# A change to a kernel

A Trainium2 kernel in raw Bass. Each change is traced through the code before it is run; then its result is given, and at the end why.

## The inputs

From the reference program:

~~~python
D_MODEL = 1024
BATCH = 1
SEQ = 512
DEPTH = 2
DEC_BATCH = 1
DEC_SEQ = 1024
PAST_LEN = 128
HEAD_DIM = 64
GRID_W = 64
Q_BLOCK = 128
ROT_DIM = HEAD_DIM // 4
ROPE_THETA = 500000.0
AXIAL_THETA = 10000.0
A_PATTERNS = ((128, 1), (512, 4), (2048, 16))
A_HEADS_PER_GROUP = 4
A_GROUPS = len(A_PATTERNS)
A_WIDTH = A_GROUPS * A_HEADS_PER_GROUP * HEAD_DIM
A_OUT = A_HEADS_PER_GROUP * HEAD_DIM
B_Q_HEADS = 12
B_KV_HEADS = 4
B_Q_WIDTH = B_Q_HEADS * HEAD_DIM
B_KV_WIDTH = B_KV_HEADS * HEAD_DIM
AB_IN = 3 * A_WIDTH + B_Q_WIDTH + 2 * B_KV_WIDTH
AB_OUT = A_OUT + B_Q_WIDTH
C_Q_HEADS = 16
C_KV_HEADS = 4
C_RADIUS = 128
C_Q_WIDTH = C_Q_HEADS * HEAD_DIM
C_KV_WIDTH = C_KV_HEADS * HEAD_DIM
C_IN = C_Q_WIDTH + 2 * C_KV_WIDTH
N_EXPERTS = 16
EXPERT_FF = 1024
CAPACITY_FACTOR = 2
N_EVEN = (DEPTH + 1) // 2
N_ODD = DEPTH // 2
NEG_INF = -1e30
EPS = 1e-6
kernel_name = "hybrid_dilated_axial_sink_ec_encoder"
_drawn_inputs = setup_inputs
def setup_inputs(seed: int = 0) -> dict:
    key = jax.random.key(seed)
    ks = jax.random.split(key, 20)
    f32 = jnp.float32
    def nrm(k, shape, scale):
        return jax.random.normal(k, shape, f32) * scale
    def gain(k, shape):
        return 1.0 + 0.05 * jax.random.normal(k, shape, f32)
    return {
        "x_prompt": nrm(ks[0], (BATCH, SEQ, D_MODEL), 1.0),
        "x_sample": nrm(ks[1], (DEC_BATCH, DEC_SEQ, D_MODEL), 1.0),
        "norm_mix": gain(ks[2], (DEPTH, D_MODEL)),
        "norm_ffn": gain(ks[3], (DEPTH, D_MODEL)),
        "w_in_ab": nrm(ks[4], (N_EVEN, D_MODEL, AB_IN), D_MODEL ** -0.5),
        "qn_a": gain(ks[5], (N_EVEN, A_GROUPS, HEAD_DIM)),
        "kn_a": gain(ks[6], (N_EVEN, A_GROUPS, HEAD_DIM)),
        "qn_b": gain(ks[7], (N_EVEN, HEAD_DIM)),
        "kn_b": gain(ks[8], (N_EVEN, HEAD_DIM)),
        "w_out_ab": nrm(ks[9], (N_EVEN, AB_OUT, D_MODEL), AB_OUT ** -0.5),
        "w_in_c": nrm(ks[10], (N_ODD, D_MODEL, C_IN), D_MODEL ** -0.5),
        "qn_c": gain(ks[11], (N_ODD, HEAD_DIM)),
        "kn_c": gain(ks[12], (N_ODD, HEAD_DIM)),
        "sink_c": nrm(ks[13], (N_ODD, C_Q_HEADS), 0.5),
        "w_out_c": nrm(ks[14], (N_ODD, C_Q_WIDTH, D_MODEL), C_Q_WIDTH ** -0.5),
        "w_router": nrm(ks[15], (DEPTH, D_MODEL, N_EXPERTS), D_MODEL ** -0.5),
        "w_gate": nrm(ks[16], (DEPTH, N_EXPERTS, D_MODEL, EXPERT_FF), D_MODEL ** -0.5),
        "w_up": nrm(ks[17], (DEPTH, N_EXPERTS, D_MODEL, EXPERT_FF), D_MODEL ** -0.5),
        "w_down": nrm(ks[18], (DEPTH, N_EXPERTS, EXPERT_FF, D_MODEL), EXPERT_FF ** -0.5),
    }
def setup_inputs(seed=0):
    import zlib
    import numpy as np
    out = dict(_drawn_inputs(seed))
    spreads = {}
    factors = {'norm_mix': 2.91,
     'qn_a': 5.127,
     'kn_a': 5.827,
     'qn_b': 5.88,
     'kn_b': 5.768,
     'qn_c': 5.93,
     'kn_c': 6.644,
     'sink_c': 8.0}
    for name, (base, spread) in spreads.items():
        noise = np.random.default_rng([zlib.crc32(name.encode()), seed]).standard_normal(out[name].shape)
        drawn = base * np.exp(spread * noise) if base else spread * noise
        out[name] = __import__('jax').numpy.asarray(drawn.astype(out[name].dtype))
    for name, factor in factors.items():
        out[name] = (out[name] * factor).astype(out[name].dtype)
    return out
~~~

## The kernel

This version passes the check below. Parts that the changes do not touch are left out, as marked.

~~~python
from contextlib import ExitStack
import numpy as np
import concourse.bass as bass
from concourse import mybir
F32 = mybir.dt.float32
F32R = mybir.dt.float32r
U32 = mybir.dt.uint32
ALU = mybir.AluOpType
ACT = mybir.ActivationFunctionType
AX = mybir.AxisListType
P = 128
SEQ, DEC_SEQ = 512, 1024
TOK = SEQ + DEC_SEQ
NT = TOK // P
PT = SEQ // P
D = 1024
KD = D // P
HD = 64
# ... lines 19 to 22 left out
CAP_P, CAP_S = 2 * SEQ // NE, 2 * DEC_SEQ // NE
CAP = CAP_P + CAP_S
EPS = 1e-6
SCALE = HD ** -0.5
REC = HD + 2
BLK = 4
# ... lines 29 to 31 left out
    tiles = []
# ... lines 33 to 41 left out
    part = []
    for kind in ("a1", "a4", "a16"):
        c, s = angles(positions(kind), HD // 4, 500000.0)
        part.append(np.stack([np.concatenate([c, c], -1), np.concatenate([-s, s], -1)], 2))
    part = np.stack(part).transpose(2, 0, 1, 3, 4)
# ... lines 47 to 59 left out
class Phase:
    def __init__(self, nc, state):
        self.nc, self.state = nc, state
        self.mem, self.sems, self.names = ExitStack(), ExitStack(), []
        state["n"] += 1
    def sb(self, name, shape, dt=F32):
        return self.mem.enter_context(self.nc.sbuf_tensor(f"{name}_{self.state['n']}", shape, dt))
    def psum(self, name, shape):
        return self.mem.enter_context(self.nc.psum_tensor(f"{name}_{self.state['n']}", shape, F32))
    def sem(self, name):
        s = self.sems.enter_context(self.nc.semaphore(f"{name}_{self.state['n']}"))
        self.names.append(s)
        return s
    def pool_dma_sem(self, name):
        return self.state["kept"].enter_context(self.nc.semaphore(f"{name}_{self.state['n']}"))
# ... lines 75 to 83 left out
    def __init__(self, eng, sem, base=0):
        self.eng, self.sem, self.base, self.n = eng, sem, base, 0
    def link(self, ins):
        ins.then_inc(self.sem, 1)
        self.n += 1
        self.eng.wait_ge(self.sem, self.base + self.n)
def wait_alone(eng, sem, value, tally):
    eng.wait_ge(sem, value)
    eng.sem_inc(tally, 1)
def spread(ap, axis, n):
    ap = ap.unsqueeze(axis)
    shape = list(ap.shape)
    shape[axis] = n
    return ap.broadcast_to(shape)
# ... lines 98 to 103 left out
    for _ in range(n):
        pe.matmul(bank, ident, ident, start=True, stop=True)
# ... lines 106 to 135 left out
    return first, last - first, base + (first - t + 1) * P
def token_rows(rows, t, kind):
    g = t >= PT
# ... lines 139 to 145 stand in the diff
    def __init__(self, steps, turns, fresh, have, follows, split_out=()):
        self.have, self.follows, self.split_out = have, follows, split_out
        self.kinds = [st["kind"] for st in steps for _ in range(turns)]
        self.N, self.nq = len(self.kinds), steps[0]["nq"]
        self.total, self.dense = self.N * NT, self.kinds[0] == "b"
        self.units, self.groups = [], []
        for i, kind in enumerate(self.kinds):
# ... lines 153 to 164 left out
        self.norms = [(i, t) for i in range(self.N) if fresh[i] for t in range(NT)]
        self.norm_of = {(i, t): n for n, (i, t) in enumerate(self.norms)}
        self.events = self.dense_order() if self.dense else self.banded_order()
        self.count_batches()
    def unit(self, i, heads, new_group):
        segs = [(h, t) + keys(self.kinds[i], t) for h, t in heads]
# ... lines 171 to 191 left out
        pairs, events, started = self.nq // 2, [], bool(self.norm_of.get((0, 0)) == 0)
# ... lines 193 to 219 left out
    def dense_order(self):
# ... lines 221 to 225 left out
            tiles = [("P", i * NT + t) for t in range(PT + 2 if i == 0 else PT, NT)]
# ... lines 227 to 245 left out
        events = [("N", 0, 0), ("N", 0, 1), ("W", 0), ("W", 1), ("N", 1, 0), ("N", 1, 1), ("W", 2), ("W", 3)]
        turned, since = -1, {}
        def turn_up_to(n):
            nonlocal turned
            while turned < n:
# ... lines 251 to 262 stand in the diff
                if turned + 1 in since and since[turned + 1] >= 1:
# ... lines 264 to 277 stand in the diff
        for u, (_, _, batches, _) in enumerate(self.units):
            for k, blocks in enumerate(batches):
                m = self.batch0[-1] + k
# ... lines 281 to 284 left out
                for s in spots:
                    last_in[s] = m
# ... lines 287 to 293 stand in the diff
                for k in range(len(self.units[e[1]][2])):
                    self.room["R", e[1], k] = len(self.rooms)
# ... lines 296 to 302 stand in the diff
    ph = Phase(nc, state)
    hTh, hTl = hT
    rt, em = roots[:, :, :, 0], roots[:, :, :, 1]
    squaring = name != "a"
    NS = len(steps)
    nq, nkv = steps[0]["nq"], steps[0]["nkv"]
    turns = steps[0]["w"].shape[0] - 1
    nh = nq + nkv
    NC = (nq + 2 * nkv) * HD
    dense, raw_out = name == "b", name == "a"
    KC = 512 if dense else 3 * P
    W = 64 if dense else 16
    S1, R1 = (2, 16) if dense else (1, 8)
    OC = REC if raw_out else HD
    N = turns * NS
    total = N * NT
    KW = KD // WQ
    pairs, single = nq // 2, nq % 2
# ... lines 321 to 327 stand in the diff
    fresh = [(order_of[i - 1] if i else None if name != "a" else 0) != order_of[i] for i in range(N)]
    have = WQ if loaded else 0
    skip = WQ if split else 0
    work = Work(steps, turns, fresh, skip, follow is not None, w_out["split"] if w_out else ())
    units, groups, events, batch0 = work.units, work.groups, work.events, work.batch0
    UT = len(units)
    wh, wl, raw, ident, ring0 = ring["high"], ring["low"], ring["raw"], ring["ident"], ring["first"]
    own = N * WQ
# ... lines 336 to 344 stand in the diff
    ss = ph.sb("ss", [P, 2, nh])
    ms = ph.sb("ms", [P, 2, nh])
# ... lines 347 to 359 stand in the diff
    rden = ph.sb("rden", [P, 4, SG])
    osb = ph.sb("osb", [P, OR, nq, OC])
    if masks is not None:
        MW = masks.shape[1]
        maskf = ph.sb("maskf", [P, MW])
# ... lines 365 to 370 left out
    psS = ph.psum("psS", [P, 2, 1024])
    psT = ph.psum("psT", [P, 2, 512])
    psP = ph.psum("psP", [P, 512])
    psO = ph.psum("psO", [P, 512])
    const_in, ident_in, gn_in = ph.sem("const_in"), ph.sem("ident_in"), ph.sem("gn_in")
    w_in = [ph.sem(f"w_in{x}") for x in range(RING)]
    x_in = [ph.sem(f"x_in{x}") for x in range(XH)]
    x_turned, x_high, x_low = ph.sem("x_turned"), ph.sem("x_high"), ph.sem("x_low")
    x_squared, rt_ready = ph.sem("x_squared"), ph.sem("rt_ready")
    w_high, w_split = ph.sem("w_high"), ph.sem("w_split")
    projected, evacuated, squared = ph.sem("projected"), ph.sem("evacuated"), ph.sem("squared")
    summed, gained, crossed = ph.sem("summed"), ph.sem("gained"), ph.sem("crossed")
    rstd_ready, normed, turned = ph.sem("rstd_ready"), ph.sem("normed"), ph.sem("turned")
    high_out, low_out = ph.sem("high_out"), ph.sem("low_out")
    scored, max_ready, exp_done = ph.sem("scored"), ph.sem("max_ready"), ph.sem("exp_done")
    p_turned, pT_dve, pT_act = ph.sem("p_turned"), ph.sem("pT_dve"), ph.sem("pT_act")
    pv_done, o_done, stored = ph.sem("pv_done"), ph.sem("o_done"), [ph.sem(f"stored{x}") for x in range(OR)]
# ... lines 388 to 395 stand in the diff
    def cols(q):
        return follow["cols"] if q >= own else NC
    def spot_of(q):
        return (ring0 + q) % RING
    def weights(q):
        if q >= own:
# ... lines 402 to 407 stand in the diff
        return slice(p % NT * P, (p % NT + 1) * P)
    def room_of(*key):
        return psT[:, work.room[key] % 2]
    def tile_done(g):
        i, segs = units[groups[g][-1]][0:2]
        return [i * NT + s[1] for s in segs if s[0] == nq - 1] if dense else [i * NT + segs[0][1]]
    with nc.Block() as block:
        @block.sync
        def _(sp):
            halves = 2 * len(work.norms)
            def load_x(x):
                if x >= halves:
                    return
                i, t = work.norms[x // 2]
# ... lines 422 to 428 stand in the diff
                if q >= RING:
                    i, quarter = divmod(q - RING, WQ)
                    sp.wait_ge(projected, 2 * (i * NT + NT - 1) + quarter // 2 + 1)
                sp.dma_start(raw_quarter(q), weights(q)).then_inc(w_in[(q - have) % RING], 16)
            def reorder_roots():
                sp.dma_start(roots_out.rearrange("(t p) x -> p t x", p=P), roots[:, 0]).then_inc(roots_stored, 16)
                sp.wait_ge(roots_stored, 16)
                for s, st in enumerate(steps[1:], 1):
                    for first, n in ((0, SEQ), (SEQ, DEC_SEQ)):
                        stride = STRIDES[st["kind"]][first > 0]
                        rows = roots_out[first:first + n].rearrange("(u p r) x -> p r u x", p=P, r=stride)
                        at = roots[:, s, first // P:(first + n) // P].rearrange("p (r u) x -> p r u x", r=stride)
                        sp.dma_start(at, rows).then_inc(roots_in, 16)
# ... lines 442 to 448 stand in the diff
                    sp.dma_start(sinks[:, :], sink).then_inc(mask_in, 16)
            if name == "b":
                sp.dma_start(ident, identity).then_inc(ident_in, 16)
# ... lines 452 to 475 left out
            for e in events:
                if e[0] == "N" and 2 * e[1] + e[2] >= early:
                    load_x(2 * e[1] + e[2] + XH)
# ... lines 479 to 485 stand in the diff
                        sp.dma_start(steps[s]["out"](turn, t), osb[:, p % OR].rearrange("p h c -> p (h c)"))\
                          .then_inc(stored[p % OR], 16)
                    if w_out is not None and e[1] == total - 4:
                        sp.wait_ge(projected, 2 * total)
                        for n in range(2):
                            if not raw_out:
                                p = total - NT + PT + n
                                sp.wait_ge(stored[p % OR], 16 * (p // OR + 1))
# ... lines 494 to 500 left out
        def _(pool):
# ... lines 502 to 504 left out
            def token_root(n):
                i, t = work.norms[n]
                b, at = n % 2, (slice(None), order_of[i], slice(t, t + 1))
                wait_alone(pool, x_squared, 2 * n + 2, tally)
# ... lines 509 to 513 left out
            def head_roots(p):
                b = p % 2
                s, _, t = place(p)
                wait_alone(pool, evacuated, p + 1, tally)
                if p >= 2:
                    wait_alone(pool, normed, p - 1, tally)
# ... lines 520 to 531 stand in the diff
                                              ALU.mult, ALU.add))
                pool.tensor_tensor(rstd[:, b, :], ms[:, b, :], half[:, :], ALU.pow).then_inc(rstd_ready, 1)
            first = True
            for e in events:
                if squaring and e[0] == "N" and e[2] == 1:
                    token_root(e[1])
# ... lines 538 to 543 stand in the diff
        def _(act):
            def weight_high(q):
                if q < have:
                    act.wait_ge(loaded[q], 16)
                else:
                    act.wait_ge(w_in[(q - have) % RING], 16 * ((q - have) // RING) + 16)
                for k in range(KW):
                    ins = act.mul(wh[:, spot_of(q), k, 0:cols(q)], raw_quarter(q)[:, k], gn[:, q % WQ * KW + k:q % WQ * KW + k + 1])
                ins.then_inc(w_high, 1)
            def x_square(n, h):
# ... lines 554 to 560 stand in the diff
                         room_of("N", n, h).rearrange("p (k c) -> p k c", c=P)).then_inc(x_high, 1)
            def evacuate(p):
                b, (s, _, t) = p % 2, place(p)
                if p >= 2:
                    act.wait_ge(gained, p - 1)
                if squaring:
                    act.wait_ge(rt_ready, work.norm_of[0, t] + 1)
                elif p % (NT * turns) == 0 and s:
# ... lines 569 to 575 stand in the diff
                    act.wait_ge(turned, p - 1)
                act.activation(xn[:, p % 2, 0:nh * HD], xr[:, p % 2, :], ACT.Square).then_inc(squared, 1)
            def high(p):
                ps = room_of("T", p)
                act.wait_ge(turned, p + 1)
                act.copy(qT[:, 0:2 * pairs, tile_cols(p)].rearrange("p (a b) c -> p a b c", b=2),
                         spread(ps[:, 0:pairs * P].rearrange("p (a c) -> p a c", c=P), 2, 2))
                if single:
                    act.copy(qT[0:HD, nq - 1, tile_cols(p)], ps[0:HD, pairs * P:pairs * P + P])
                act.copy(kT[:, :, 0, tile_cols(p)], ps[:, kblk:TC].rearrange("p (h c) -> p h c", c=P)).then_inc(high_out, 1)
            def exponentials(u):
                g = work.group_of[u]
                off = sum(len(units[x][1]) for x in groups[g] if x < u)
                segs = units[u][1]
                act.wait_ge(max_ready, u + 1)
# ... lines 591 to 601 stand in the diff
                ins.then_inc(exp_done, 1)
            def copy_turned(u, k):
                act.wait_ge(p_turned, batch0[u] + k + 1)
# ... lines 605 to 611 stand in the diff
                while given < n:
                    exponentials(given)
                    given += 1
            def squares():
                while to_square:
                    x_square(*to_square.pop(0))
            for e in events:
                if e[0] == "N":
                    x_high_part(e[1], e[2])
                    if squaring:
                        to_square.append(e[1:])
                    if e[1] == 0 and not dense:
                        squares()
# ... lines 625 to 639 stand in the diff
                    if e[2] == 1:
                        evacuate(e[1])
                        square(e[1])
# ... lines 643 to 645 left out
                if e[0] == "OH":
                    act.wait_ge(w_out["loaded"][e[1]], 16)
                    act.copy(oh[:, e[1] * KW:(e[1] + 1) * KW, :], ring["w_out"][:, e[1]]).then_inc(out_high, 1)
# ... lines 649 to 654 left out
        def _(dve):
# ... lines 656 to 664 left out
            def weight_low(q):
                dve.wait_ge(w_high, q - skip + 1)
                for k in range(KW):
                    ins = dve.scalar_tensor_tensor(wl[:, spot_of(q), k, 0:cols(q)], raw_quarter(q)[:, k],
# ... lines 669 to 671 left out
            def x_low_part(n, h):
                dve.wait_ge(x_high, 2 * n + h + 1)
                ks, tc = slice(h * KD // 2, (h + 1) * KD // 2), tile_cols(work.norms[n][1])
                dve.tensor_tensor(hTl[:, ks, tc], room_of("N", n, h).rearrange("p (k c) -> p k c", c=P),
                                  hTh[:, ks, tc].bitcast(F32), ALU.subtract).then_inc(x_low, 1)
            def total_of(p):
                b = p % 2
                dve.wait_ge(squared, p + 1)
                if p >= 2:
                    dve.wait_ge(rstd_ready, p - 1)
                dve.tensor_reduce(ss[:, b, :], xn[:, b, 0:nh * HD].rearrange("p (h c) -> p h c", c=HD), AX.X, ALU.add)\
                   .then_inc(summed, 1)
            def rotate(p):
# ... lines 685 to 694 stand in the diff
                if p >= 2:
                    dve.wait_ge(turned, p - 1)
                x = xg[:, b, :].rearrange("p (h c) -> p h c", c=HD)
# ... lines 698 to 704 left out
            def low(p):
                ps, tc = room_of("T", p), tile_cols(p)
# ... lines 707 to 711 left out
                dve.tensor_tensor(kT[:, :, 1, tc], ps[:, kblk:TC].rearrange("p (h c) -> p h c", c=P),
                                  kT[:, :, 0, tc].bitcast(F32), ALU.subtract).then_inc(low_out, 1)
            def maximum(u):
                g = work.group_of[u]
                i, segs = units[u][0:2]
                ns, w = len(segs), segs[0][3] * P
# ... lines 718 to 732 stand in the diff
                else:
                    h0 = i % turns * nq + segs[0][0]
                    chain.link(dve.scalar_tensor_tensor(nbias[:, r, hs], nmax[:, r, hs], -SCALE, nsink[:, h0:h0 + 2],
                                                        ALU.mult, ALU.min))
                    dve.tensor_tensor(sbias[:, r, hs], nbias[:, r, hs], sinks[:, h0:h0 + 2], ALU.add).then_inc(max_ready, 1)
            def output(g):
                i, segs = units[groups[g][-1]][0:2]
                r, ns = g % 4, sum(len(units[u][1]) for u in groups[g])
                h, t = units[groups[g][0]][1][0][0:2]
                dve.wait_ge(exp_done, groups[g][-1] + 1)
                dd = den
                if sink is not None:
                    chain.link(dve.tensor_tensor(den2[:, r, :], den[:, r, :], esink[:, r, :], ALU.add))
                    dd = den2
# ... lines 747 to 756 stand in the diff
                    out = osb[:, p % OR]
                    dve.tensor_copy(out[:, :, 0:HD], o)
# ... lines 759 to 767 stand in the diff
                nonlocal stage
                while stage < x:
                    (total_of, rotate, scale)[stage](tile)
                    stage += 1
            def copies(u):
                for k in range(len(units[u][2])):
                    if not work.by_act(u, k):
                        dve.wait_ge(p_turned, batch0[u] + k + 1)
                        if work.before[u, k] >= 0:
                            dve.wait_ge(pv_done, work.before[u, k] + 1)
                        (slot, at), w = work.spot(u, k), len(units[u][2][k]) * P
                        dve.tensor_copy(pT[:, slot, at:at + w], room_of("R", u, k)[:, 0:w]).then_inc(pT_dve, 1)
# ... lines 780 to 795 stand in the diff
                    if not dense:
                        tile_up_to(3)
                if e[0] == "P" and e[2] == 1:
# ... lines 799 to 801 left out
                    tile, stage = e[1], 0
                    if not dense:
# ... lines 804 to 813 stand in the diff
                    dve.tensor_tensor(ol[:, ks, :], ring["w_out"][:, e[1]], oh[:, ks, :].bitcast(F32), ALU.subtract)
        @block.tensor
        def _(pe):
# ... lines 817 to 822 stand in the diff
                if r >= 2:
                    kind, n, *k = work.rooms[r - 2]
                    if kind == "T":
# ... lines 826 to 831 stand in the diff
                x = 2 * n + h
# ... lines 833 to 839 stand in the diff
                if half == 0 and p:
                    pe.wait_ge(evacuated, p)
# ... lines 842 to 851 left out
            def turn(p):
                b, ps = p % 2, room_of("T", p)
# ... lines 854 to 884 left out
            def weigh(g):
                if g:
                    pe.wait_ge(o_done, g)
                off = 0
                for u in groups[g]:
                    segs = units[u][1]
                    for k, blocks in enumerate(units[u][2]):
                        copied(u, k)
                        slot, at = work.spot(u, k)
                        for x, (c, j) in enumerate(blocks):
                            h, t, k0, nk, mask = segs[c]
                            kv = min(h, nkv - 1)
                            ins = pe.matmul(psO[:, (off + c) * HD:(off + c + 1) * HD],
                                            pT[:, slot, at + x * P:at + (x + 1) * P],
# ... lines 899 to 904 stand in the diff
            for e in events:
                if e[0] == "N":
# ... lines 907 to 912 left out
                    turn(e[1])
                if e[0] == "S":
# ... lines 915 to 922 stand in the diff
AFF_ROWS = 112
EARLY = 8
# ... lines 925 to 930 left out
def output_phase(nc, state, o_parts, arec, x_rows, gain, gain_col, w_router, ring, w_out, y_rows, h_rows, lists):
    ph = Phase(nc, state)
    aff, best, at = lists
    KW = KD // WQ
    ph.sb("room", [P, 3 * KD * D + 2 * D])
    wraw, ident, wh, wl, ob = ring["w_out"], ring["ident"], ring["out_high"], ring["out_low"], ring["out_rows"]
# ... lines 937 to 942 left out
    xb = ph.sb("xb", [P, 2, D])
# ... lines 944 to 964 left out
    const_in, w_split, high_w = ph.sem("const_in"), ph.sem("w_split"), ph.sem("high_w")
    o_in, x_in = [ph.sem("o_in0"), ph.sem("o_in1")], [ph.sem("x_in0"), ph.sem("x_in1")]
    merge_max, merge_exp, merged = ph.sem("merge_max"), ph.sem("merge_exp"), ph.sem("merged")
    turned, oh_out, ol_out = ph.sem("turned"), ph.sem("oh_out"), ph.sem("ol_out")
    multiplied, y_ready, squared = ph.sem("multiplied"), ph.sem("y_ready"), ph.sem("squared")
# ... lines 970 to 974 left out
    choice_order, tally, gained = ph.sem("choice_order"), ph.sem("tally"), ph.sem("gained")
# ... lines 976 to 983 left out
    tiles = lambda rows: rows.rearrange("(t p) d -> t p d", p=P)
# ... lines 985 to 1275 left out
        self.aff, self.best, self.at = lists
# ... lines 1277 to 1279 left out
        self.ps, self.ident, self.idx, self.gate = ps, ident, idx, gate
        self.order, self.found, self.turned = ph.sem("topk_order"), ph.sem("found"), ph.sem("topk_turned")
        self.chosen = ph.sem("chosen")
    def vector(self, dve):
        best, at, atf, aff = self.best, self.at, self.atf, self.aff
        back, backf, cols, late, n = self.back, self.backf, self.cols, self.late, AFF_ROWS
        first, second = slice(64, 64 + NE), slice(96, 96 + NE)
        chain = Chain(dve, self.order)
# ... lines 1288 to 1309 left out
        for k, rows in enumerate((self.best, self.atf, self.back, self.backf)):
# ... lines 1311 to 1316 left out
    ph = Phase(nc, state)
# ... lines 1318 to 1320 left out
    N = len(chunks)
# ... lines 1322 to 1333 left out
    cs, cp = ph.sb("cs", [P, D]), ph.sb("cp", [CAP_P, D])
# ... lines 1335 to 1350 left out
    pool_order, tally = ph.sem("pool_order"), ph.sem("tally")
# ... lines 1352 to 1620 left out
def encoder(nc, a, stop=99):
# ... lines 1622 to 1631 left out
    with ExitStack() as ctx:
        state = {"n": 0, "old": [], "stack": None, "kept": ctx}
        idx = ctx.enter_context(nc.sbuf_tensor("idx", [P, 64], U32))
        gate = ctx.enter_context(nc.sbuf_tensor("gate", [P, 64], F32))
        roots = ctx.enter_context(nc.sbuf_tensor("roots", [P, 3, NT, 2], F32))
        roots_out = dram("roots_out", (TOK, 2))
        ident = ctx.enter_context(nc.sbuf_tensor("ident", [P, P], F32))
        low_at = -(-nc.sbuf_base // 32) * 32
        low = ctx.enter_context(nc.sbuf_tensor("ring_low", [P, RING, KD // WQ, NC_MAX], F32R))
# ... lines 1641 to 1658 left out
        def moe(layer, o_parts, rec, loaded, x_in, follow=()):
            with nc.sbuf_tensor(f"aff{layer}", [AFF_ROWS, SEQ], F32) as aff, \
                    nc.sbuf_tensor(f"best{layer}", [AFF_ROWS, CAP_S], F32) as best, \
# ... lines 1662 to 1706 left out
    def gains(q, k, nq, nkv=1):
        return rows(np.concatenate([q] * nq + [k] * nkv))
    part, axial = rope_tables()
# ... lines 1710 to 1731 left out
~~~

## The check

Each version is built for the chip and then run in the instruction-level simulator with its race detector on. The run must end, and the outputs must be finite and agree with the reference within bounds. A version can fail by a data race, a semaphore race, a deadlock, NaN or inf, wrong values, a read of memory that it has not written, or a refusal by the build. The simulator fills memory that was never written with NaN and refuses most reads of bytes that still belong to an earlier tile.

## Change 1, to the kernel above

~~~diff
--- before.py
+++ after.py
@@ -139,7 +139,7 @@
     stride, first, n, u = STRIDES[kind][g], SEQ * g, (SEQ, DEC_SEQ)[g], t - PT * g
     r, part = divmod(u, n // stride // P)
     return rows[first:first + n].rearrange("(i r) c -> r i c", r=stride)[r, part * P:(part + 1) * P]
-RING, LAG, HELD = 6, 5, 4
+RING, LAG, HELD, SLOTS = 6, 5, 4, 3
 NC_MAX = 6 * HD
 LEAST = -3.0e38
 class Work:
@@ -251,12 +251,15 @@
                 turned += 1
                 events.append(("T", turned))
         for kind, n in plan:
+            if kind == "U" and n:
+                events += [("R", n), ("V", n - 1, 1)]
+            elif kind == "U":
+                events.append(("R", n))
             if kind == "P":
                 turn_up_to(n - 2)
                 events.extend(self.projection(n, self.norm_of.get((0, n + 2)) if n < NT else None))
                 since[n] = 0
             elif kind == "U":
-                events.append(("R", n))
                 if n + 2 < len(self.units):
                     turn_up_to(self.units[n + 2][3])
                     events.append(("S", n + 2))
@@ -264,14 +267,16 @@
                     turn_up_to(turned + 1)
                 for p in since:
                     since[p] += 1
-                events.append(("V", n))
+                if n:
+                    events.append(("O", n - 1))
+                events.append(("V", n, 0))
             else:
                 if kind == "S":
                     turn_up_to(self.units[n][3])
                 events.append((kind, n))
-        return events
+        return events + [("V", len(self.units) - 1, 1), ("O", len(self.units) - 1)]
     def by_act(self, u, k):
-        return k == 0 or (self.dense and u % 2 == 1)
+        return k == 0
     def count_batches(self):
         self.batch0, self.copies, n_act, n_dve = [0], [], 0, 0
         last_in, self.before = {}, {}
@@ -287,7 +292,7 @@
             self.batch0.append(self.batch0[-1] + len(batches))
         self.rooms, self.room = [], {}
         for e in self.events:
-            if e[0] in "TN":
+            if e[0] in "TNO":
                 self.room[e] = len(self.rooms)
                 self.rooms.append(e)
             if e[0] == "R":
@@ -296,7 +301,7 @@
                     self.rooms.append(("R", e[1], k))
     def spot(self, u, k):
         if self.dense:
-            return (self.batch0[u] + k) % 2, 0
+            return (self.batch0[u] + k) % SLOTS, 0
         return u % (self.nq // 2), self.units[u][2][k][0][0] * 3 * P
 def attention_phase(nc, state, name, steps, hT, roots, x_rows, norm_gain, identity, masks, mask0, table, roots_out, sink=None,
                     ring=None, loaded=None, split=False, follow=None, w_out=None):
@@ -321,7 +326,7 @@
     kblk = (pairs + single) * P
     TC = kblk + nkv * P
     OR = 4 if dense else 2
-    XH = {"b": 4, "a": 2, "c": 3}[name]
+    XH = {"b": 3, "a": 2, "c": 3}[name]
     HC = D // 2
     SG = 2 if dense else nq
     order_of = [st["order"] for st in steps for _ in range(turns)]
@@ -336,9 +341,10 @@
     oh, ol = ring["out_high"], ring["out_low"]
     gn = ph.sb("gn", [P, KD])
     gains = ph.sb("gains", [P, NS, nh * HD])
-    rope = ph.sb("rope", [P, NS, NT, 2, W])
+    rope = ph.sb("rope", [P, NT + 1, 3 * R1] if dense else [P, NS, NT, 2, W])
     half = ph.sb("half", [P, nh])
-    xb = ph.sb("xb", [P, XH, HC])
+    if not dense:
+        xb = ph.sb("xb", [P, XH, HC])
     ssx = ph.sb("ssx", [P, 2, 2])
     mx = ph.sb("mx", [P, 2])
     xr = ph.sb("xr", [P, 2, nh * HD])
@@ -347,13 +353,23 @@
     rstd = ph.sb("rstd", [P, 2, nh])
     xg = ph.sb("xg", [P, 2, nh * HD])
     qx = ph.sb("qx", [P, 2, nh, W])
-    qc = ph.sb("qc", [P, nh, W])
+    if not dense:
+        qc = ph.sb("qc", [P, nh, W])
     xn = ph.sb("xn", [P, 2, (nq + 2 * nkv) * HD])
+    qT_at = -(-nc.sbuf_base // 32) * 32
     qT = ph.sb("qT", [P, nq, TOK], F32R)
+    if dense:
+        x_places = [nc.alloc_sbuf_tensor_at(f"xb{x}_{state['n']}", [P, HC], F32, offset=qT_at + 4 * (x * TOK + TOK - HC))
+                    for x in range(XH)]
     kT = ph.sb("kT", [P, nkv, 2, TOK], F32R)
-    V = ph.sb("V", [P, NT, nkv * HD])
+    V = ph.sb("V", [P, NT, 2 * HD], F32R) if dense else ph.sb("V", [P, NT, nkv * HD])
     prob = ph.sb("prob", [P, 2, 2 * KC])
-    pT = ph.sb("pT", [P, 2, BLK * P]) if dense else ph.sb("pT", [P, nq // 2, 2 * KC])
+    if dense:
+        pT = ph.sb("pT", [P, SLOTS, BLK, 2, P], F32R)
+        v32 = ph.sb("v32", [P, 2, HD])
+        oT = ph.sb("oT", [P, 2, 2 * P])
+    else:
+        pT = ph.sb("pT", [P, nq // 2, 2 * KC])
     nmax = ph.sb("nmax", [P, 4, SG])
     nbias = ph.sb("nbias", [P, 4, SG])
     den = ph.sb("den", [P, 4, SG])
@@ -388,8 +404,10 @@
     dve_order, pool_order, sink_ready = ph.sem("dve_order"), ph.sem("pool_order"), ph.sem("sink_ready")
     half_ready, tally = ph.sem("half_ready"), ph.sem("tally")
     out_high = ph.sem("out_high")
+    v_split, o_summed, o_turned = ph.sem("v_split"), ph.sem("o_summed"), ph.sem("o_turned")
+    o_added, rden_ready = ph.sem("o_added"), ph.sem("rden_ready")
     mask_in, roots_stored, roots_in = ph.sem("mask_in"), ph.sem("roots_stored"), ph.sem("roots_in")
-    NCONST, NMASK = 1 + NS, (masks is not None) + (sink is not None)
+    NCONST, NMASK = (4 if dense else 1) + NS, (masks is not None) + (sink is not None)
     def place(p):
         i, t = divmod(p, NT)
         return i // turns, i % turns, t
@@ -402,6 +420,10 @@
             return follow["w"].rearrange("p (q k c) -> q p k c", q=WQ, c=cols(q))[q - own]
         i = q // WQ
         return steps[i // turns]["w"][i % turns].rearrange("p (q k c) -> q p k c", q=WQ, c=NC)[q % WQ]
+    def x_half(x):
+        return x_places[x % XH][:, :] if dense else xb[:, x % XH]
+    def o_half(u, c):
+        return psO[:, c * 2 * P:c * 2 * P + 2 * P] if len(units[u][1]) > 1 else psO[:, u % 2 * 2 * P:u % 2 * 2 * P + 2 * P]
     def raw_quarter(q):
         return raw[:, spot_of(q), :, 0:cols(q)]
     def tile_cols(p):
@@ -422,7 +444,7 @@
                 if x >= XH:
                     sp.wait_ge(x_squared if squaring else x_turned, x - XH + 1)
                 rows = token_rows(x_rows, t, work.kinds[i])
-                sp.dma_start(xb[:, x % XH], rows[:, x % 2 * HC:(x % 2 + 1) * HC]).then_inc(x_in[x % XH], 16)
+                sp.dma_start(x_half(x), rows[:, x % 2 * HC:(x % 2 + 1) * HC]).then_inc(x_in[x % XH], 16)
             def load_w(q):
                 if q >= own + WQ * (follow is not None):
                     return
@@ -442,7 +464,12 @@
             def load_constants():
                 for s, st in enumerate(steps):
                     sp.dma_start(gains[:, s, :], st["gain"]).then_inc(const_in, 16)
-                sp.dma_start(rope[:, :, :, :, :], table).then_inc(const_in, 16)
+                if dense:
+                    for tiles, at, c in ((slice(0, NT), slice(0, NT), 0), (slice(0, 1), slice(NT, NT + 1), 2 * R1)):
+                        sp.dma_start(rope[:, at, 0:R1], table[:, 0, tiles, 0, c:c + R1]).then_inc(const_in, 16)
+                        sp.dma_start(rope[:, at, R1:3 * R1], table[:, 0, tiles, 1, c:c + 2 * R1]).then_inc(const_in, 16)
+                else:
+                    sp.dma_start(rope[:, :, :, :, :], table).then_inc(const_in, 16)
                 if masks is not None:
                     sp.dma_start(maskf[:, :], masks).then_inc(mask_in, 16)
                 if sink is not None:
@@ -479,7 +506,7 @@
                 if e[0] == "P" and e[1] % NT == NT - 1:
                     for quarter in (0, 1):
                         load_w(e[1] // NT * WQ + RING + 2 * e[2] + quarter)
-                if e[0] == "V":
+                if e[0] == ("O" if dense else "V"):
                     for p in tile_done(e[1]):
                         s, turn, t = place(p)
                         sp.wait_ge(o_done, e[1] + 1)
@@ -520,12 +547,19 @@
                 pool.tensor_tensor(xg[:, b, :], xr[:, b, :], gains[:, s, :], ALU.mult).then_inc(gained, 1)
                 pool.wait_ge(gained, p + 1)
                 x = xg[:, b, :].rearrange("p (h c) -> p h c", c=HD)
-                sn = rope[:, s, t, 1, :]
+                if dense:
+                    pool.tensor_tensor(V[:, t, HD:], v32[:, b, :], V[:, t, 0:HD].bitcast(F32), ALU.subtract).then_inc(v_split, 1)
                 for a in range(S1):
                     for f in range(2):
                         c0, c1 = (2 * a + f) * R1, (2 * a + 1 - f) * R1
-                        ins = pool.tensor_tensor(qx[:, b, :, c0:c0 + R1], x[:, :, c1:c1 + R1],
-                                                 spread(sn[:, c0:c0 + R1], 1, nh), ALU.mult)
+                        sn = rope[:, NT if a else t, (1 + f) * R1:(2 + f) * R1] if dense else rope[:, s, t, 1, c0:c0 + R1]
+                        ins = pool.tensor_tensor(qx[:, b, :, c0:c0 + R1], x[:, :, c1:c1 + R1], spread(sn, 1, nh), ALU.mult)
+                if dense:
+                    wait_alone(pool, squared, p + 1, tally)
+                    turned_x = xr[:, b, :].rearrange("p (h c) -> p h c", c=HD)
+                    for c0 in range(0, HD, R1):
+                        cs = rope[:, NT if c0 >= 2 * R1 else t, 0:R1]
+                        ins = pool.tensor_tensor(turned_x[:, :, c0:c0 + R1], x[:, :, c0:c0 + R1], spread(cs, 1, nh), ALU.mult)
                 ins.then_inc(crossed, 1)
                 wait_alone(pool, summed, p + 1, tally)
                 chain.link(pool.tensor_scalar(ms[:, b, :], ss[:, b, :], 1.0 / HD, em[:, steps[s]["order"], t:t + 1],
@@ -538,6 +572,8 @@
                 if e[0] == "P" and e[2] == 1:
                     if first:
                         pool.wait_ge(const_in, 16 * NCONST)
+                        if dense:
+                            chain.link(pool.tensor_scalar(gains[:, 0, 0:nq * HD], gains[:, 0, 0:nq * HD], SCALE, None, ALU.mult))
                         first = False
                     head_roots(e[1])
         @block.scalar
@@ -554,7 +590,7 @@
                 x = 2 * n + h
                 if n >= 2:
                     act.wait_ge(rt_ready, n - 1)
-                act.activation(xb[:, x % XH], xb[:, x % XH], ACT.Square, accum_out=ssx[:, n % 2, h:h + 1]).then_inc(x_squared, 1)
+                act.activation(x_half(x), x_half(x), ACT.Square, accum_out=ssx[:, n % 2, h:h + 1]).then_inc(x_squared, 1)
             def x_high_part(n, h):
                 act.wait_ge(x_turned, 2 * n + h + 1)
                 act.copy(hTh[:, h * KD // 2:(h + 1) * KD // 2, tile_cols(work.norms[n][1])],
@@ -569,7 +605,11 @@
                     act.wait_ge(roots_in, 32 * s)
                 act.wait_ge(projected, 2 * p + 2)
                 act.copy(xr[:, b, :], psP[:, 0:nh * HD])
-                act.mul(V[:, t, :], psP[:, nh * HD:NC], rt[:, steps[s]["order"], t:t + 1]).then_inc(evacuated, 1)
+                if dense:
+                    if p >= 2:
+                        act.wait_ge(v_split, p - 1)
+                    act.mul(v32[:, b, :], psP[:, nh * HD:NC], rt[:, 0, t:t + 1])
+                act.mul(V[:, t, 0:nkv * HD], psP[:, nh * HD:NC], rt[:, steps[s]["order"], t:t + 1]).then_inc(evacuated, 1)
             def square(p):
                 act.wait_ge(evacuated, p + 1)
                 if p >= 2:
@@ -591,11 +631,11 @@
                 if u >= 2:
                     act.wait_ge(p_turned, batch0[u - 1])
                 if g >= 4:
-                    act.wait_ge(o_done, g - 3)
+                    act.wait_ge(rden_ready if dense else o_done, g - 3)
                 for c, (h, t, k0, nk, mask) in enumerate(segs):
                     x = off + c
                     ins = act.activation(prob[:, u % 2, c * KC:c * KC + nk * P], psS[:, u % 2, c * 512:c * 512 + nk * P],
-                                         ACT.Exp, bias=nbias[:, g % 4, x:x + 1], scale=SCALE,
+                                         ACT.Exp, bias=nbias[:, g % 4, x:x + 1], scale=1.0 if dense else SCALE,
                                          accum_out=den[:, g % 4, x:x + 1])
                 if sink is not None and u == groups[g][-1]:
                     ins = act.activation(esink[:, g % 4, :], sbias[:, g % 4, :], ACT.Exp)
@@ -605,7 +645,18 @@
                 if work.before[u, k] >= 0:
                     act.wait_ge(pv_done, work.before[u, k] + 1)
                 (slot, at), w = work.spot(u, k), len(units[u][2][k]) * P
-                act.copy(pT[:, slot, at:at + w], room_of("R", u, k)[:, 0:w]).then_inc(pT_act, 1)
+                if dense:
+                    act.copy(pT[:, slot, :, 0, :], room_of("R", u, k).rearrange("p (x c) -> p x c", c=P)).then_inc(pT_act, 1)
+                else:
+                    act.copy(pT[:, slot, at:at + w], room_of("R", u, k)[:, 0:w]).then_inc(pT_act, 1)
+            def divide(u):
+                segs = units[u][1]
+                act.wait_ge(rden_ready, u + 1)
+                act.wait_ge(o_added, u + 1)
+                for c, (h, t, *_) in enumerate(segs):
+                    out = osb[:, (units[u][0] * NT + t) % OR, h]
+                    ins = act.mul(out, out, rden[:, u % 4, c:c + 1])
+                ins.then_inc(o_done, 1)
             scored_units, given, to_square = 0, 0, []
             def exponentials_up_to(n):
                 nonlocal given
@@ -625,15 +676,19 @@
                 if e[0] == "R":
                     exponentials_up_to(e[1] + 1)
                     for k in range(len(units[e[1]][2])):
-                        if work.by_act(e[1], k):
+                        if dense or work.by_act(e[1], k):
                             copy_turned(e[1], k)
                     exponentials_up_to(scored_units)
                 if e[0] == "S":
                     scored_units = e[1] + 1
                 if e[0] == "T":
+                    if dense:
+                        squares()
                     high(e[1])
                     if not dense:
                         exponentials_up_to(scored_units)
+                if e[0] == "O":
+                    divide(e[1])
                 if e[0] == "P":
                     exponentials_up_to(scored_units - dense)
                     squares()
@@ -685,10 +740,14 @@
                 b = p % 2
                 s, _, t = place(p)
                 x = xg[:, b, :].rearrange("p (h c) -> p h c", c=HD)
-                dve.wait_ge(gained, p + 1)
-                chain.link(dve.tensor_tensor(qc[:, :, :], x[:, :, 0:W], spread(rope[:, s, t, 0, :], 1, nh), ALU.mult))
+                if dense:
+                    part = xr[:, b, :].rearrange("p (h c) -> p h c", c=HD)
+                else:
+                    part = qc[:, :, :]
+                    dve.wait_ge(gained, p + 1)
+                    chain.link(dve.tensor_tensor(part, x[:, :, 0:W], spread(rope[:, s, t, 0, :], 1, nh), ALU.mult))
                 dve.wait_ge(crossed, p + 1)
-                chain.link(dve.tensor_tensor(x[:, :, 0:W], qc[:, :, :], qx[:, b, :, :], ALU.add))
+                chain.link(dve.tensor_tensor(x[:, :, 0:W], part, qx[:, b, :, :], ALU.add))
             def scale(p):
                 b = p % 2
                 dve.wait_ge(rstd_ready, p + 1)
@@ -718,15 +777,15 @@
                 off = sum(len(units[x][1]) for x in groups[g] if x < u)
                 r, hs = g % 4, slice(off, off + ns)
                 dve.wait_ge(scored, u + 1)
-                if masks is None:
-                    ins = dve.tensor_reduce(nmax[:, r, hs], psS[:, u % 2, :].rearrange("p (c k) -> p c k", c=ns)[:, :, 0:w],
-                                            AX.X, ALU.max)
-                else:
-                    at = segs[0][4] - mask0
-                    for c in range(ns):
-                        ps = psS[:, u % 2, c * 512:c * 512 + w]
-                        ins = dve.tensor_tensor_reduce(ps, ps, maskf[:, at:at + w], 1.0, LEAST, ALU.add, ALU.max,
-                                                       nmax[:, r, off + c:off + c + 1])
+                if dense:
+                    dve.tensor_reduce(nbias[:, r, hs], psS[:, u % 2, :].rearrange("p (c k) -> p c k", c=ns)[:, :, 0:w],
+                                      AX.X, ALU.max, negate=True).then_inc(max_ready, 1)
+                    return
+                at = segs[0][4] - mask0
+                for c in range(ns):
+                    ps = psS[:, u % 2, c * 512:c * 512 + w]
+                    ins = dve.tensor_tensor_reduce(ps, ps, maskf[:, at:at + w], 1.0, LEAST, ALU.add, ALU.max,
+                                                   nmax[:, r, off + c:off + c + 1])
                 chain.link(ins)
                 if sink is None:
                     dve.tensor_scalar(nbias[:, r, hs], nmax[:, r, hs], -SCALE, None, ALU.mult).then_inc(max_ready, 1)
@@ -747,10 +806,8 @@
                 if not raw_out:
                     chain.link(dve.reciprocal(rden[:, r, 0:ns], dd[:, r, 0:ns]))
                 p = i * NT + t
-                if h == 0:
-                    for x in range(p, p + (ns if dense else 1)):
-                        if x >= OR:
-                            dve.wait_ge(stored[x % OR], 16 * (x // OR))
+                if p >= OR:
+                    dve.wait_ge(stored[p % OR], 16 * (p // OR))
                 dve.wait_ge(pv_done, batch0[groups[g][-1] + 1])
                 o = psO[:, 0:ns * HD].rearrange("p (n c) -> p n c", c=HD)
                 if raw_out:
@@ -759,9 +816,43 @@
                     dve.tensor_copy(out[:, :, HD], nbias[:, r, :])
                     ins = dve.tensor_copy(out[:, :, HD + 1], den[:, r, :])
                 else:
-                    out = osb[:, p % OR:p % OR + ns, h] if dense else osb[:, p % OR]
+                    out = osb[:, p % OR]
                     ins = dve.tensor_tensor(out, o, spread(rden[:, r, 0:ns], 2, HD), ALU.mult)
                 ins.then_inc(o_done, 1)
+            def turned_low(u, k):
+                slot = work.spot(u, k)[0]
+                dve.wait_ge(pT_act, batch0[u] + k + 1)
+                dve.tensor_tensor(pT[:, slot, :, 1, :], room_of("R", u, k).rearrange("p (x c) -> p x c", c=P),
+                                  pT[:, slot, :, 0, :].bitcast(F32), ALU.subtract).then_inc(pT_dve, 1)
+            def join(u):
+                segs = units[u][1]
+                dve.wait_ge(pv_done, batch0[u] + 2)
+                if u >= 2:
+                    dve.wait_ge(o_turned, u - 1)
+                for c in range(len(segs)):
+                    ins = dve.tensor_reduce(oT[:, u % 2, c * P:(c + 1) * P], o_half(u, c).rearrange("p (f c) -> p c f", f=2),
+                                            AX.X, ALU.add)
+                ins.then_inc(o_summed, 1)
+            def add_halves(u):
+                i, segs = units[u][0:2]
+                ns, (h, t) = len(segs), segs[0][0:2]
+                if u >= 4:
+                    dve.wait_ge(o_done, u - 3)
+                dve.wait_ge(exp_done, u + 1)
+                dve.reciprocal(rden[:, u % 4, 0:ns], den[:, u % 4, 0:ns]).then_inc(rden_ready, 1)
+                p = i * NT + t
+                if h == 0:
+                    for x in range(p, p + ns):
+                        if x >= OR:
+                            dve.wait_ge(stored[x % OR], 16 * (x // OR))
+                dve.wait_ge(o_turned, u + 1)
+                dve.tensor_reduce(osb[:, p % OR:p % OR + ns, h],
+                                  room_of("O", u)[:, 0:ns * P].rearrange("p (n f c) -> p n c f", f=2, c=HD),
+                                  AX.X, ALU.add).then_inc(o_added, 1)
+            waiting = []
+            def maxima():
+                while waiting:
+                    maximum(waiting.pop(0))
             tile, stage = -1, 3
             split_high = [e[1] for e in events if e[0] == "OH"]
             def tile_up_to(x):
@@ -780,16 +871,25 @@
             for e in events:
                 if e[0] == "N":
                     x_low_part(e[1], e[2])
-                if e[0] == "R":
+                if e[0] == "R" and dense:
+                    turned_low(e[1], 0)
+                    if e[1]:
+                        join(e[1] - 1)
+                    turned_low(e[1], 1)
+                    tile_up_to(1)
+                elif e[0] == "R":
                     copies(e[1])
-                    if dense:
-                        tile_up_to(1)
-                if e[0] == "S":
+                if e[0] == "S" and dense and e[1] > 1:
+                    waiting.append(e[1])
+                elif e[0] == "S":
                     if e[1] == 0:
                         mask_constants()
                     maximum(e[1])
-                    if dense:
-                        tile_up_to(2)
+                if e[0] == "O":
+                    if e[1] == UT - 1:
+                        join(e[1])
+                    add_halves(e[1])
+                    tile_up_to(2)
                 if e[0] == "T":
                     tile_up_to(3 if tile == e[1] else 1)
                     low(e[1])
@@ -804,10 +904,11 @@
                         tile_up_to(1)
                 if e[0] == "W":
                     weight_low(e[1])
-                if e[0] == "V":
+                if e[0] == "V" and dense:
+                    maxima()
+                    tile_up_to(3)
+                elif e[0] == "V":
                     output(e[1])
-                    if dense:
-                        tile_up_to(3)
                 if e[0] == "OL":
                     dve.wait_ge(out_high, split_high.index(e[1]) + 1)
                     ks = slice(e[1] * KW, (e[1] + 1) * KW)
@@ -817,6 +918,9 @@
             if name == "b":
                 pe.wait_ge(ident_in, 16)
             def copied(u, k):
+                if dense:
+                    pe.wait_ge(pT_dve, batch0[u] + k + 1)
+                    return
                 pe.wait_ge(pT_act if work.by_act(u, k) else pT_dve, work.copies[batch0[u] + k])
             def room_free(key):
                 r = work.room[key]
@@ -826,6 +930,8 @@
                         pe.wait_ge(low_out, n + 1)
                     elif kind == "N":
                         pe.wait_ge(x_low, 2 * n + k[0] + 1)
+                    elif kind == "O":
+                        pe.wait_ge(o_added, n + 1)
                     else:
                         copied(n, k[0])
             def turn_x(n, h):
@@ -833,7 +939,7 @@
                 pe.wait_ge(x_in[x % XH], 16 * (x // XH) + 16)
                 room_free(("N", n, h))
                 for k in range(KD // 2):
-                    ins = pe.transpose(room_of("N", n, h)[:, k * P:(k + 1) * P], xb[:, x % XH, k * P:(k + 1) * P], ident)
+                    ins = pe.transpose(room_of("N", n, h)[:, k * P:(k + 1) * P], x_half(x)[:, k * P:(k + 1) * P], ident)
                 ins.then_inc(x_turned, 1)
             def project(p, half):
                 i, t = divmod(p, NT)
@@ -899,6 +1005,26 @@
                                             V[:, k0 + j, kv * HD:(kv + 1) * HD], start=(j == 0), stop=(j == nk - 1))
                         ins.then_inc(pv_done, 1)
                     off += len(segs)
+            def weigh_batch(u, k):
+                segs = units[u][1]
+                if k == 0:
+                    both = u > 0 and max(len(segs), len(units[u - 1][1])) > 1
+                    if u - 1 + both > 0:
+                        pe.wait_ge(o_summed, u - 1 + both)
+                    pe.wait_ge(v_split, units[u][3] + 1)
+                copied(u, k)
+                slot = work.spot(u, k)[0]
+                for x, (c, j) in enumerate(units[u][2][k]):
+                    k0, nk = segs[c][2:4]
+                    ins = pe.matmul(o_half(u, c), V[:, k0 + j, :], pT[:, slot, x, :, :].rearrange("p f c -> p (f c)"),
+                                    start=(j == 0), stop=(j == nk - 1))
+                ins.then_inc(pv_done, 1)
+            def turn_output(u):
+                pe.wait_ge(o_summed, u + 1)
+                room_free(("O", u))
+                for c in range(len(units[u][1])):
+                    ins = pe.transpose(room_of("O", u)[:, c * P:(c + 1) * P], oT[:, u % 2, c * P:(c + 1) * P], ident)
+                ins.then_inc(o_turned, 1)
             idle_bank = psS[:, 0, 0:P]
             if fresh[0]:
                 keep_busy(pe, idle_bank, ident, 3 if dense else 8)
@@ -915,8 +1041,12 @@
                     scores(e[1])
                 if e[0] == "R":
                     turn_probabilities(e[1])
-                if e[0] == "V":
+                if e[0] == "V" and dense:
+                    weigh_batch(e[1], e[2])
+                elif e[0] == "V":
                     weigh(e[1])
+                if e[0] == "O":
+                    turn_output(e[1])
             keep_busy(pe, idle_bank, ident, 9 if dense else 5)
     ph.close()
 ORDER = list(range(PT, NT)) + list(range(PT))
~~~

### Trace

**Step 1. Inventory, in diff order.**
- `SLOTS = 3` is added.
- `dense_order` emits R(n), V(n-1,1), S(n+2), turns, O(n-1), V(n,0) per unit, with a tail V(last,1), O(last).
- `by_act` loses its dense term. Rooms gain O. `spot` uses three slots.
- `XH` for b falls from 4 to 3.
- For b, `rope` becomes `[P, 13, 48]`; `xb` and `qc` go; three x places alias the last 512 columns of each `qT` head.
- `V` becomes `[P, 12, 128]` F32R; `pT` becomes `[P, 3, 4, 2, 128]`; `v32` and `oT` are new.
- New semaphores: `v_split`, `o_summed`, `o_turned`, `o_added`, `rden_ready`. `NCONST` becomes 5 for b.
- SP: x loads go to `x_half`, rope takes four DMAs, stores move to O.
- Pool: writes the V residue, the cosine product into `xr`, and scales the gains.
- ACT: `v32`, `divide`, copies of all turned probabilities, squares at T.
- DVE: `rotate` from `xr`, negated maximum, `turned_low`, `join`, `add_halves`, deferred maxima.
- PE: `weigh_batch`, `turn_output`, room rule for O.

**Step 2. Shapes and numbers for b.** `S1, R1 = (2, 16)` and W = 64. `single` and three x places agree with nq = 3, nkv = 1, so nh = 4 and NC = 320. TOK = 1536 and HC = 512. A unit has two batches of four blocks: one sample segment of eight key tiles, or two prompt segments of four.
Per-partition bytes: pT +8192, V +3072, v32 +512, oT +2048; rope -3648, xb -8192, qc -1024. The net is +960, and the full total cannot be formed.

**Step 3. Rope and scale.** Constants are one gain DMA plus four rope DMAs, 5 × 16, equal to `NCONST`. Row NT is taken from tile 0, columns 32 to 63. A tile holds two grid rows of 64, so column angles repeat in every tile. For f = 1 the sine slice is 32:48, which is the second loaded sine half. The q gains are multiplied by SCALE after `pool.wait_ge(const_in, ...)`; Exp then uses scale 1.0 with the negated maximum as bias. The algebra holds.

**Step 4. Is `xr` overwritten too early?** Pool waits `squared` p+1 before writing `turned_x`, so ACT's Square has read it. DVE reads it after `crossed` p+1. `evacuate(p)` overwrites the slot of p-2, and `gained` alone would not cover that DVE read. However, `turn_up_to(n - 2)` puts T(p-2) before P(p), and ACT's `high(p-2)` waits `turned`, which follows normalisation and rotation. That line closes it.

**Step 5. PSUM bank psO.** For two sample units, V(u,0) writes one half while `join(u-1)` might read the other half of the same bank. The Trainium skill's PSUM page says a TensorE write and a VectorE read of one bank and quadrant collide even at disjoint columns. Its own wait is only `o_summed` ≥ u-1. Yet O(u-1) stands before V(u,0) on PE, and `turn_output` executes `pe.wait_ge(o_summed, u + 1)` for u-1, so the join has finished. A `start` clears the bank's bits, but each accumulation group ends before the next starts.

**Step 6. Rings of the new outputs.** `oT` slot u%2 waits `o_turned` ≥ u-1. `rden` slot u%4 waits `o_done` ≥ u-3. `den` waits `rden_ready` ≥ g-3. `osb` waits `stored` at h = 0. Middle trip u = 10: slots 0, 2 and 2; the waits cover units 8, 6 and 6. Last trip: DVE's O branch joins UT-1, since no further R exists. All ordered.

**Step 7. Unit-loop deadlock?** At R(n), DVE needs p_turned(n), then V(n-1,1) for its join; PE issues R(n) before V(n-1,1), whose pT low half was made at R(n-1). ACT's exp(n+1) needs max(n+1), taken at V(n-1,0). No cycle. V(n-1,1) is delayed past any P between two units, which could let a later turn replace V tiles; the plan lines 227 to 245 are left out, so this stays undecided.

**Step 8. Aliased x places against qT.** Columns 1024 to 1535 are tiles 8 to 11. P(9) carries N(11), and T(8) comes before P(10), after it. ACT's T branch runs `squares()` before `high`, and `x_high_part` has waited `x_turned`. So x is used up before tile 8 is written.

**Step 9. Start-up with three x places.** The printed events begin N(0,0), N(0,1), W0, W1, N(1,0), N(1,1), W2, W3. N(1,1) is x = 2·1+1 = 3.
Before, XH = 4 made x = 3 a free place with no wait. Now `if x >= XH: sp.wait_ge(x_squared ..., x - XH + 1)` makes load 3 wait `x_squared` ≥ 1. Who raises it? ACT, in `x_square(0,0)`.
When does ACT run that? At N it does `x_high_part`, then `to_square.append(e[1:])`, and flushes only on `if e[1] == 0 and not dense`. For b, `dense` is true, so nothing is flushed. The other printed flushes are in T, R has none, and P calls `squares()`; all T and P events come after the opening list.
ACT therefore reaches N(1,1) with (0,0), (0,1), (1,0) still queued, and waits there: `act.wait_ge(x_turned, 4)`.
PE at N(1,1) waits `x_in[0]` ≥ 16·(3//3)+16 = 32. That needs load 3, which needs `x_squared` ≥ 1, which ACT issues only after N(1,1). The cycle is SP, PE, ACT.

**Step 10. Could something printed break the cycle?** Load order on SP cannot, because `load_x` carries the wait wherever it is called. Pool's `token_root` only waits on `x_squared`. ACT's W branch lies among left-out lines 649 to 654, so a flush there is not visible. Phase c also has XH = 3, but the `not dense` branch flushes it at N(0). Phase b lost its fourth place without gaining that flush.

**Step 11. Weighing.** The arithmetic, the psO ordering, the rings and the alias hold. Undecided is the delayed second V batch against later projections. Met first, on every schedule of the printed lines, is the start-up cycle of step 9, in the first norms of phase b. The forecast is a deadlock, with the unseen W branch as the main doubt.

Verdict before the run: it deadlocks (chance of passing: 36 in 100).

### Result

The version failed with a data race.

~~~text
RaceCondition: Single-core race (core 0)
WRITE(qT_1) without proper synchronization with prior op WRITE(xb2_1_56) which is Activation instruction #126, but this WRITE is only synchronized with Activation instructions through #123.
Prior Instruction I-1667 : ACT Activation wait:S[rt_ready_1]>=10 out=[dt.float32@xb2_1_56_set:[[512, 128], [1, 512]], dt.float32@ssx_1_set+3:[[4, 128], [1, 1]]] in=[dt.float32@xb2_1_56_set:[[512, 128], [1, 512]], 0, 1, 0] func=ActivationFunctionType.Square  update:S[x_squared_1]++1
Current Instruction I-1670 : ACT TensorCopy out=[dt.float32r@qT_1_set+4096:[[4608, 64], [1, 128]]] in=[dt.float32@psT_1_set+128:[[1024, 64], [1, 128]]] 
~~~

## Trying a fix

The later write is `high(8)` on ACT: offset 4096 is 2 × 1536 + 1024, head 2, tile 8, on 64 partitions. The prior write is `x_square(11, 1)`: its wait `rt_ready` ≥ 10 gives n = 11, and `ssx`+3 gives h = 1. So x = 23, and 23 % 3 = 2 is the place `xb2`, on those same bytes. The T branch calls `squares()` and then `high`; the former only increments `x_squared`, and `high` waits for `turned`. Queue order alone leaves Activation #126 unfinished, with ordering proved only through #123. Step 8 took issue order for completion. The change's `x_places` alias sets this off. ACT must wait for its squares before the first copy into any place, so the wait belongs ahead of both `qT` copies.

~~~diff
--- before.py
+++ after.py
@@ -618,4 +618,6 @@
             def high(p):
                 ps = room_of("T", p)
+                if dense and p == NT - HC // P:
+                    act.wait_ge(x_squared, 2 * len(work.norms))
                 act.wait_ge(turned, p + 1)
                 act.copy(qT[:, 0:2 * pairs, tile_cols(p)].rearrange("p (a b) c -> p a b c", b=2),
~~~

Phase b has 12 norms, so the wait at p = 12 - 4 = 8 is for all 24 squares. The message shows the last of them issued before this copy, so the wait can be met. It also covers the other two places, later tiles, and through `high_out` the DVE writes. The patch takes no space. The main risk is hidden: the delayed second V batch against the next turn's projections, and the left-out slot bookkeeping, are first exercised after this point. Chance of passing: 68 in 100.

The patched version passed the check.

The pass confirms that the added wait cures the reported race; the patched version was not run on a chip. It gives up one overlap: ACT's last Square of the x halves with its first copy of tile 8. No printed line shows another place to mend. The forecast's "first exercised after this point" is a guess at the left-out plan: units may already run before T(8). The pass settles both named risks in the simulator only. That `high_out` carries the wait to the DVE writes rests on left-out lines 707 to 711.

## Why change 1 failed

The rule that decides the case comes from the message: on ACT, a later write to the same bytes needs a wait that covers the earlier one or an explicit drain, and program order on ACT does not supply it.

Before the change, `xb` was a buffer of its own, so no `qT` copy met the bytes of a Square.

Harm on a chip is unclear. The Trainium skill calls ScalarE strict FIFO and says that back-to-back ACTIVATEs overlap. Its measured same-engine staleness concerns reads after writes, not two writes.

The trace in hindsight. Step 8 visited the exact place and closed it wrongly with "So x is used up before tile 8 is written". `x_high_part`'s wait on `x_turned` covers PE's transposes, not the in-place Square that follows. Step 11 repeated the error when it said that the alias holds.

Steps 9 to 11 forecast a start-up cycle. The first message refutes it, since the run reached the Square of x = 23, and the patched version keeps those waits and ends. Step 9 assumed that nothing flushes the queue before N(1,1). Step 10 had noted that the W branch was unseen, so the cycle was never certain on the printed lines, against step 11's "on every schedule of the printed lines".

Step 7's undecided delay of the second V batch did not fail the patched version in the simulator.

To carry over. When a change makes a buffer alias another tensor, check for a completion wait or an explicit drain between the last write of the old use and the first write of the new one, even when ACT issues both; being earlier in ACT's program does not satisfy this race detector.
